# A change to a kernel

A Trainium2 kernel in Tile. Each change is traced through the code before it is run; then its result is given, and at the end why.

## The inputs

From the reference program:

~~~python
D_MODEL = 1024
BATCH = 1
SEQ = 512
DEPTH = 2
GRID_W = 64
HEAD_DIM = 64
A_HEADS = 8
A_KV_HEADS = 2
B_HEADS = 8
B_KV_HEADS = 2
C_HEADS = D_MODEL // HEAD_DIM
Q_BLOCK = 128
WINDOW = 128
NA_KH = 8
NA_KW = 16
MEM_TOKENS = 256
MEM_HEADS = 4
MEM_HEAD_DIM = D_MODEL // MEM_HEADS
D_FF = 256 * ((8 * D_MODEL // 3 + 255) // 256)
ROPE_THETA = 10000.0
LN_EPS = 1e-5
RMS_EPS = 1e-6
ALPHA = (2.0 * DEPTH) ** 0.25
BETA = (8.0 * DEPTH) ** -0.25
N_EVEN = (DEPTH + 1) // 2
N_ODD = DEPTH // 2
A_Q = A_HEADS * HEAD_DIM
A_KV = A_KV_HEADS * HEAD_DIM
B_Q = B_HEADS * HEAD_DIM
B_KV = B_KV_HEADS * HEAD_DIM
AB_IN = A_Q + 2 * A_KV + B_Q + 2 * B_KV
AB_OUT = (A_HEADS + B_HEADS) * HEAD_DIM
AB_SPLITS = [A_Q, A_Q + A_KV, A_Q + 2 * A_KV, A_Q + 2 * A_KV + B_Q, A_Q + 2 * A_KV + B_Q + B_KV]
C_WIDTH = C_HEADS * HEAD_DIM
kernel_name = "hybrid_axial_window_neighbourhood_encoder"
_drawn_inputs = setup_inputs
def setup_inputs(seed: int = 0) -> dict:
    key = jax.random.key(seed)
    ks = jax.random.split(key, 20)
    nrm = jax.random.normal
    f32 = jnp.float32
    d_sc = D_MODEL ** -0.5
    return {
        "x": nrm(ks[0], (BATCH, SEQ, D_MODEL), f32),
        "mem": nrm(ks[1], (BATCH, MEM_TOKENS, D_MODEL), f32),
        "ln_g": 1.0 + 0.02 * nrm(ks[2], (DEPTH, 4, D_MODEL), f32),
        "ln_b": 0.02 * nrm(ks[3], (DEPTH, 4, D_MODEL), f32),
        "ffn_w_gate": nrm(ks[4], (DEPTH, 2, D_MODEL, D_FF), f32) * d_sc,
        "ffn_w_up": nrm(ks[5], (DEPTH, 2, D_MODEL, D_FF), f32) * d_sc,
        "ffn_w_down": nrm(ks[6], (DEPTH, 2, D_FF, D_MODEL), f32) * (D_FF ** -0.5) * BETA,
        "ab_w_in": nrm(ks[7], (N_EVEN, D_MODEL, AB_IN), f32) * d_sc,
        "ab_w_out": nrm(ks[8], (N_EVEN, AB_OUT, D_MODEL), f32) * (AB_OUT ** -0.5) * BETA,
        "ab_q_gain": 1.0 + 0.02 * nrm(ks[9], (N_EVEN, HEAD_DIM), f32),
        "ab_k_gain": 1.0 + 0.02 * nrm(ks[10], (N_EVEN, HEAD_DIM), f32),
        "ab_sink": 0.5 * nrm(ks[11], (N_EVEN, B_HEADS), f32),
        "c_w_in": nrm(ks[12], (N_ODD, D_MODEL, 3 * C_WIDTH), f32) * d_sc,
        "c_w_out": nrm(ks[13], (N_ODD, C_WIDTH, D_MODEL), f32) * (C_WIDTH ** -0.5) * BETA,
        "c_rpb": 0.1 * nrm(ks[14], (N_ODD, C_HEADS, 2 * NA_KH - 1, 2 * NA_KW - 1), f32),
        "mem_w_q": nrm(ks[15], (DEPTH, D_MODEL, D_MODEL), f32) * d_sc,
        "mem_w_kv": nrm(ks[16], (DEPTH, D_MODEL, 2 * D_MODEL), f32) * d_sc,
        "mem_w_o": nrm(ks[17], (DEPTH, D_MODEL, D_MODEL), f32) * d_sc * BETA,
    }
def setup_inputs(seed=0):
    import zlib
    import numpy as np
    out = dict(_drawn_inputs(seed))
    spreads = {}
    factors = {'ab_q_gain': 8.0, 'ab_k_gain': 8.0, 'ab_sink': 8.0, 'c_rpb': 8.0}
    for name, (base, spread) in spreads.items():
        noise = np.random.default_rng([zlib.crc32(name.encode()), seed]).standard_normal(out[name].shape)
        drawn = base * np.exp(spread * noise) if base else spread * noise
        out[name] = __import__('jax').numpy.asarray(drawn.astype(out[name].dtype))
    for name, factor in factors.items():
        out[name] = (out[name] * factor).astype(out[name].dtype)
    return out
~~~

## The kernel

This version passes the check below. Parts that the changes do not touch are left out, as marked.

~~~python
import heapq
import math
from contextlib import ExitStack
import numpy as np
import concourse.bass as bass
import concourse.tile as tile
from concourse import mybir
from concourse._compat import with_exitstack
from concourse.masks import make_identity
F32 = mybir.dt.float32
F32R = mybir.dt.float32r
BF16 = mybir.dt.bfloat16
I32 = mybir.dt.int32
AF = mybir.ActivationFunctionType
ALU = mybir.AluOpType
AX = mybir.AxisListType
P = 128
ADDED = (2, 4)
D = 1024
S = 512
NT = S // P
KB = D // P
DFF = 2816
MEM = 256
GRID_W = 64
ROWS = S // GRID_W
ALPHA = 4.0 ** 0.25
LN_EPS = 1e-5
RMS_EPS = 1e-6
BIG = 1e30
C_BLOCKS = [(0, 24, 0), (8, 32, 1), (24, 32, 1), (40, 24, 2)]
BIAS_W = 32
BIAS_L, BIAS_R = 8, 8
class Op:
    __slots__ = ("engine", "ns", "call", "deps", "users", "wait", "ready", "end", "frees", "index", "rank", "dma")
class Space:
    def __init__(self, bufs):
        self.free = [0.0] * bufs
        self.queue = []
        self.next = 0
class Recorder:
    def __init__(self, graph, name):
        self.graph, self.name = graph, name
    def __getattr__(self, method):
        return lambda *args, **kw: self.graph.record(self.name, method, args, kw)
class Graph:
    LATENCY = {"tensor": 55.0, "vector": 36.0, "scalar": 36.0, "gpsimd": 85.0, "sync": 60.0}
    PATIENT = ("vector", "scalar")
    ENGINES = ("tensor", "vector", "scalar", "gpsimd", "sync")
    def __init__(self, tc):
        self.tc, self.nc = tc, tc.nc
        self.ops, self.spaces, self.tiles = [], {}, {}
        for e in self.ENGINES:
            setattr(self, e, Recorder(self, e))
        self.banks, self.after = None, None
    def tile(self, pool, shape, dtype, tag, name, bufs):
        space = self.spaces.setdefault(tag, Space(bufs))
        t = pool.tile(shape, dtype, tag=tag, name=name, bufs=bufs)
        key = t[:].tensor.name
        info = {"space": space, "users": set(), "log": [], "bank": pool is self.banks}
        self.tiles[key] = info
        space.queue.append(info)
        return t
    @staticmethod
    def extent(ap):
        dims = [list(d) for d in ap.ap]
        step = abs(dims[0][0]) or 1
        p0, lo = divmod(ap.offset, step)
        inner = [d for d in dims[1:] if d[1] > 1 and d[0] != 0]
        lo += sum(d[0] * (d[1] - 1) for d in inner if d[0] < 0)
        inner = sorted((abs(d[0]), d[1]) for d in inner)
        size = 1
        while inner and inner[0][0] <= size:
            size += inner[0][0] * (inner[0][1] - 1)
            inner.pop(0)
        runs = [lo]
        for stride, n in inner:
            runs = [r + stride * i for r in runs for i in range(n)]
        if len(runs) > 16:
            runs, size = [min(runs)], max(runs) + size - min(runs)
        return p0, p0 + dims[0][1], tuple((r, r + size) for r in sorted(runs))
    @staticmethod
    def cost(engine, method, out, ins, kw):
        n = 1
        for d in (out if method != "tensor_reduce" else ins[0]).ap[1:]:
            n *= d[1]
        wide = any(z.space == bass.MemoryType.PSUM for z in ins + [out]) if engine != "sync" else False
        if method == "dma_start":
            return max(n * out.ap[0][1] * 4 / 300.0, 600.0) if engine == "sync" else 600.0
        if engine == "tensor":
            return max((n + 32) / 2.4, 110)
        small = sum(1 for z in ins if z.ap[-1][1] == 1 and n > 1)
        if engine == "vector":
            if method in ("tensor_copy", "tensor_scalar") and not wide:
                n = n / 2
            return n / 0.96 + 152 + 60 * (small > 0) + 83 * ("accum_out" in kw)
        if engine == "scalar":
            return n / 1.2 + (165 if wide else 195) + 95 * small + 190 * ("accum_out" in kw)
        return n * {"tensor_scalar": 2.85, "memset": 0.9}.get(method, 2.2) + {"memset": 60}.get(method, 180)
    def record(self, engine, method, args, kw):
        kw = dict(kw)
        aps = [z for z in list(args) + list(kw.values()) if hasattr(z, "tensor")]
        outs = [kw[k] for k in ("out", "accum_out") if k in kw]
        if "out" not in kw:
            outs.insert(0, args[0])
# ... lines 106 to 113 left out
        if self.after and engine in self.after[1]:
            op.deps.add(self.after[0])
        for z, writes in [(z, False) for z in ins] + [(z, True) for z in outs]:
            info = self.tiles.get(z.tensor.name)
            if info is None:
                continue
            p0, p1, runs = self.extent(z)
            opens = writes and kw.get("start", False)
            keep = []
            for q, w, a0, a1, other in info["log"]:
# ... lines 124 to 135 left out
    def emit(self):
# ... lines 137 to 148 left out
        def release(op, t):
            op.ready = max(op.ready, t)
            op.wait -= 1
            if op.wait == 0:
                heapq.heappush(heaps[op.engine], (op.ready, op.rank, op.index, op))
        def grant(space):
            while space.next < len(space.queue) and space.free:
                info = space.queue[space.next]
                space.next += 1
                if info["users"]:
                    t = heapq.heappop(space.free)
                    for op in info["users"]:
                        release(op, t)
        def arrive(e):
            while heaps[e] and heaps[e][0][0] <= now[e]:
                _, rank, i, op = heapq.heappop(heaps[e])
                heapq.heappush(ready[e], (rank, i, op))
# ... lines 166 to 172 left out
        while done < len(self.ops):
# ... lines 174 to 199 left out
            now[e] = t + op.ns
            late = {"sync": 2600.0, "tensor": 165.0}.get(e, 5000.0 if op.dma else 0.0)
            end = now[e] + late
            done += 1
            for u in op.users:
                release(u, now[e] if e == u.engine and not op.dma else end + self.LATENCY[u.engine])
            touched = set()
            for info in op.frees:
                info["left"] -= 1
                info["at"] = max(info.get("at", 0.0), end)
                if info["left"] == 0:
                    heapq.heappush(info["space"].free, info["at"] + 60.0)
                    touched.add(info["space"])
            for space in touched:
                grant(space)
class Kernel:
    def __init__(self, ctx, tc, a, out):
        self.tc, self.a, self.out = tc, a, out
        self.nc = Graph(tc)
        pool = lambda name, bufs, **kw: ctx.enter_context(tc.tile_pool(name=name, bufs=bufs, **kw))
        self.cst = pool("cst", 1)
        self.big = pool("big", 1)
        self.t2p = pool("t2p", 1)
        self.slp = pool("slp", 1)
        self.sm = pool("sm", 8)
        self.psp = self.nc.banks = pool("psp", 8, space=bass.MemoryType.PSUM)
        self.dram = pool("dram", 1, space=bass.MemoryType.DRAM)
        self.n = 0
        self.keep = False
    def name(self, s):
        self.n += 1
        return f"{s}_{self.n}"
    BUFS = {"t2": 14, "slab": 31, "a": 3, "d": 2, "t": 3}
    def tile(self, pool, shape, dt, tag, bufs=None):
        return self.nc.tile(pool, shape, dt, tag, self.name(tag), bufs or self.BUFS.get(tag, 1))
    def t2(self, dt=F32R, shape=(P, 512)):
        return self.tile(self.t2p, list(shape), dt, "t2")
    def slab(self, dt=F32R, shape=(P, 1024)):
        return self.tile(self.slp, list(shape), dt, "slab")
    def pair(self):
        z = self.slab(F32R, (P, 2, 512))
        return z[:, 0, :], z[:, 1, :]
    def ps(self, tag):
        return self.tile(self.psp, [P, 512], F32, tag)
    def small(self, n, tag, bufs=8):
        return self.tile(self.sm, [P, n], F32, tag, bufs)
    def split(self, src, hi, lo, scale=None):
        nc = self.nc
        if scale is None:
            nc.scalar.copy(hi, src)
            nc.vector.tensor_tensor(out=lo, in0=src, in1=hi.bitcast(F32), op=ALU.subtract)
        else:
            nc.scalar.activation(hi, src, AF.Copy, scale=scale)
            nc.vector.scalar_tensor_tensor(
                out=lo, in0=src, scalar=scale, in1=hi.bitcast(F32), op0=ALU.mult, op1=ALU.subtract
            )
    def mm3(self, ps, st, mv, first, last, **kw):
        mm = self.nc.tensor.matmul
        mm(ps, st[0], mv[0], start=first, stop=False, **kw)
        mm(ps, st[0], mv[1], start=False, stop=False, **kw)
        mm(ps, st[1], mv[0], start=False, stop=last, **kw)
    def wide(self, raw, shape, added=False):
        nc = self.nc
        hi, lo = self.slab(F32R, (P, *shape)), self.slab(F32R, (P, *shape))
        nc.scalar.copy(hi, raw)
        if added:
            nc.scalar.activation(lo, raw, AF.Copy, scale=-1.0)
            nc.gpsimd.dma_start(out=lo, in_=raw, accum_op=ALU.add)
        else:
            nc.vector.tensor_tensor(out=lo, in0=raw, in1=hi.bitcast(F32), op=ALU.subtract)
        return hi, lo
    def weights(self, srcs, shape, added=False):
        raw = self.slab(F32, (P, *shape))
        for part, src in srcs:
            self.nc.sync.dma_start(out=part(raw), in_=src)
        return self.wide(raw, shape, added)
    def w_block(self, w, r0, nr, c0, nc_, added=False):
        src = w[r0 : r0 + nr * P, c0 : c0 + nc_].rearrange("(k p) f -> p k f", p=P)
        return self.weights([(lambda r: r, src)], (nr, nc_), added)
    def w_cols(self, w, c0, added=False):
        return [self.w_block(w, 512 * i, 4, c0, 256, added) for i in range(2)]
    def w_cols512(self, w, c0, added=False):
        return [self.w_block(w, 256 * i, 2, c0, 512, added) for i in range(4)]
    def w_rows(self, w, r0, c0=None, added=False):
        if c0 is not None:
            hi, lo = self.w_block(w, r0, 2, c0, 512, added)
            return [(hi[:, b], lo[:, b]) for b in range(2)]
        got = [self.w_block(w, r0 + P * b, 1, 0, D, added) for b in range(2)]
        return [(hi[:, 0], lo[:, 0]) for hi, lo in got]
    def w_rows_pairs(self, w, r0, c0=None, added=False):
        def block(b, n, cols):
            srcs = []
            for s in range(2):
                r = r0 + 256 * s + 64 * b
                srcs.append(
                    (lambda z, s=s: z[64 * s : 64 * s + 64], w[r : r + 64 * n, cols].rearrange("(b p) f -> p b f", p=64))
                )
            return self.weights(srcs, (n, cols.stop - cols.start), added)
        if c0 is None:
            return [(hi[:, 0], lo[:, 0]) for hi, lo in (block(b, 1, slice(0, D)) for b in range(2))]
        return block(0, 2, slice(c0, c0 + 512))
    def rsqrt(self, sums, n, tag, mean, eps):
        nc = self.nc
        y = self.small(n, tag + "y")
        nc.vector.tensor_scalar(y, sums, mean, eps, ALU.mult, ALU.add)
        nc.gpsimd.tensor_tensor(out=y, in0=y, in1=self.nhalf[:, :n], op=ALU.pow)
        return y
    def to_features(self, t):
# ... lines 308 to 310 left out
        for q in range(2):
# ... lines 312 to 317 left out
            if self.keep:
                if t % 2 == 0:
                    self.quarters[q, t // 2] = self.slab(F32, (P, 4, 256))
                nc.scalar.copy(self.quarters[q, t // 2][:, :, (t % 2) * P : (t % 2) * P + P], ps.rearrange("p (k n) -> p k n", k=4))
    def mix(self, dst, x, y, op, engine="vector"):
        getattr(self.nc, engine).tensor_tensor(out=dst, in0=x, in1=y, op=op)
        return dst
    def mixed_features(self):
        b, quarter = self.quarters, lambda: self.slab(F32, (P, 4, 256))
        t1 = self.mix(quarter(), b[0, 1], b[0, 0], ALU.subtract)
        t2 = self.mix(quarter(), b[1, 1], t1, ALU.subtract)
        part = lambda k, n: [z[:, 4 * k : 4 * k + 4, 256 * n : 256 * n + 256] for z in (self.xh, self.xl)]
        self.right = {1: part(0, 0), 2: part(1, 0), 3: part(1, 1)}
        self.right[6] = self.wide(t2, (4, 256))
        self.right[5] = self.wide(t1, (4, 256))
        t3 = self.mix(b[0, 1], b[1, 1], b[0, 1], ALU.subtract)
        self.right[7] = self.wide(t3, (4, 256))
        t4 = self.mix(b[1, 0], b[1, 0], t2, ALU.subtract)
        self.right[4] = part(0, 1)
        self.split(t4, *self.right[4])
    def xT(self, k, lo, hi):
        return self.xh[:, k, lo:hi], self.xl[:, k, lo:hi]
    def load_ln(self, i):
        got = []
        for name in ("ln_g", "ln_b"):
            z = self.slab(F32)
            self.nc.gpsimd.dma_start(out=z, in_=self.a[name][i : i + 1, :].broadcast_to([P, D]))
            got.append(z)
        return got
    def layer_norm(self, t, st, gb):
        nc = self.nc
        g, b = gb
        x = self.x[t]
        nmu = self.small(1, "nmu")
        nc.vector.tensor_scalar(nmu, st[:, 0:1], st[:, 1:2], -1.0 / D, ALU.add, ALU.mult)
        var = self.small(1, "var")
        nc.scalar.activation(self.junk, x, AF.Square, bias=nmu, scale=1.0, accum_out=var)
        y = self.slab(F32)
        nc.vector.scalar_tensor_tensor(out=y, in0=x, scalar=nmu, in1=g, op0=ALU.add, op1=ALU.mult)
        r = self.rsqrt(var, 1, "ln", 1.0 / D, LN_EPS / ALPHA**2)
        nc.vector.scalar_tensor_tensor(out=x, in0=y, scalar=r, in1=b, op0=ALU.mult, op1=ALU.add)
    def down_bank(self, acts, wts, t, h, coef, tag="d"):
        ps = self.ps(tag)
        for i, (act, w) in enumerate(zip(acts, wts)):
            self.mm3(ps, [z[:, t * P : (t + 1) * P] for z in act], w, i == 0, i == len(acts) - 1)
        v = self.x[t][:, h * 512 : (h + 1) * 512]
        self.nc.vector.scalar_tensor_tensor(out=v, in0=ps, scalar=coef, in1=v, op0=ALU.mult, op1=ALU.add)
    def down(self, acts, wts, coef, ln=None):
        nc = self.nc
        n = len(acts)
        for t in range(NT):
            st = self.small(2, "st") if ln else None
            for h in range(2):
                ps = self.ps("d")
                for i in range(n):
                    a = [z[:, t * P : (t + 1) * P] for z in acts[i]]
                    w = [z[:, h * 512 : (h + 1) * 512] for z in wts[i]]
                    self.mm3(ps, a, w, i == 0, i == n - 1)
                v = self.x[t][:, h * 512 : (h + 1) * 512]
                acc = {"accum_out": st[:, h : h + 1]} if ln else {}
                nc.vector.scalar_tensor_tensor(out=v, in0=ps, scalar=coef, in1=v, op0=ALU.mult, op1=ALU.add, **acc)
            if ln:
                self.layer_norm(t, st, ln["gb"])
                self.keep = ln["keep"]
                if ln["last"]:
                    dst = self.out.rearrange("(r c) d -> c r d", c=GRID_W)[16 * t : 16 * t + 16]
                    nc.sync.dma_start(out=dst, in_=self.x[t])
                else:
                    self.to_features(t)
    def project(self, w, b, ps, lo, hi):
        for k in range(KB):
            st = [z[:, k % 4, b * P : (b + 1) * P] for z in w[k // 4]]
            self.mm3(ps[:, lo:hi], st, self.xT(k, lo, hi), k == 0, k == KB - 1)
    def gated(self, pg, pu, n=512, dst=None):
        nc = self.nc
        sg = self.t2(F32)
        nc.scalar.activation(sg[:, :n], pg, AF.Silu)
        if dst is None:
            nc.vector.tensor_tensor(out=sg[:, :n], in0=pu, in1=sg[:, :n], op=ALU.mult)
        else:
            halves = lambda z: z[:, :n].rearrange("p (s n) -> p s n", s=2)
            nc.vector.tensor_tensor(out=dst, in0=halves(pu), in1=halves(sg), op=ALU.mult)
        return sg
# ... lines 401 to 429 left out
    def hidden(self, wg, wu, c0, dst):
        nc = self.nc
        w = {}
        for name, z, r in (("11", wg, 0), ("21", wu, 0), ("22", wu, 512), ("12", wg, 512)):
            w[name] = self.slab(F32, (P, 4, 256))
            nc.sync.dma_start(out=w[name], in_=z[r : r + 512, c0 : c0 + 256].rearrange("(k p) f -> p k f", p=P))
        shape, new = (4, 256), lambda: self.slab(F32, (P, 4, 256))
        left = {1: self.wide(w["11"], shape, 1 in ADDED)}
        s1 = self.mix(new(), w["21"], w["22"], ALU.add)
        left[2] = self.wide(w["12"], shape, 2 in ADDED)
        s2 = self.mix(new(), s1, w["11"], ALU.subtract)
        left[6] = self.wide(s2, shape, 6 in ADDED)
        left[5] = self.wide(s1, shape, 5 in ADDED)
        s3 = self.mix(w["21"], w["11"], w["21"], ALU.subtract)
        left[7] = self.wide(s3, shape, 7 in ADDED)
        s4 = self.mix(s2, w["12"], s2, ALU.subtract)
        left[3] = self.wide(s4, shape, 3 in ADDED)
        left[4] = self.wide(w["22"], shape, 4 in ADDED)
        def product(m, ps, first):
            for b in range(2):
                for k in range(4):
                    st = [z[:, k, b * P : (b + 1) * P] for z in left[m]]
                    mv = [z[:, k, :] for z in self.right[m]]
                    self.mm3(ps[:, b * 256 : b * 256 + 256], st, mv, first and b == k == 0, k == 3, skip_group_check=True)
        pa, pb, pc = self.ps("a"), self.ps("a"), self.ps("a")
        v, u, y = (self.t2(F32) for _ in range(3))
        flat = lambda z: z.rearrange("p b n -> p (b n)")
        product(1, pa, True)
# ... lines 458 to 474 left out
    def split_pair(self, z):
        hi, lo = self.pair()
        if len(z.shape) == 3:
            self.split(z, *(y.rearrange("p (s n) -> p s n", s=z.shape[1]) for y in (hi, lo)))
        else:
            self.split(z, hi, lo)
        return hi, lo
    def down_fast(self, h1, h2, w, r1, r2, coef, u2):
# ... lines 483 to 486 left out
        def mix(dst, x, y, op):
            nc.vector.tensor_tensor(out=dst, in0=x, in1=y, op=op)
            return dst
        bs = {}
        for name, r, c in (("11", r1, 0), ("12", r1, 512), ("22", r2, 512), ("21", r2, 0)):
            z = self.slab(F32, (P, 2, 512))
            nc.sync.dma_start(out=z, in_=w[r : r + 256, c : c + 512].rearrange("(b p) f -> p b f", p=P))
            bs[name] = z
        wide = lambda z: self.wide(z, (2, 512))
        left, right = {}, {}
        left[1] = self.split_pair(a11)
        right[1] = wide(bs["11"])
        t1 = mix(self.slab(F32, (P, 2, 512)), bs["12"], bs["11"], ALU.subtract)
        t2 = mix(self.slab(F32, (P, 2, 512)), bs["22"], t1, ALU.subtract)
        t3 = mix(bs["12"], bs["22"], bs["12"], ALU.subtract)
        s1 = mix(self.t2(F32), a21, a22, ALU.add)
        s2 = mix(self.t2(F32), s1, a11, ALU.subtract)
        left[6], right[6] = self.split_pair(s2), wide(t2)
        hh, hl = wide(h2.rearrange("p s b n -> p s (b n)"))
        left[2], left[4] = (hh[:, 0], hl[:, 0]), (hh[:, 1], hl[:, 1])
        right[2] = wide(bs["21"])
        t4 = mix(bs["21"], bs["21"], t2, ALU.subtract)
        left[5], right[5] = self.split_pair(s1), wide(t1)
        s3 = mix(self.t2(F32), a11, a21, ALU.subtract)
        left[7], right[7] = self.split_pair(s3), wide(t3)
        s4 = mix(self.t2(F32), a12, s2, ALU.subtract)
        left[3], right[3] = self.split_pair(s4), wide(bs["22"])
        right[4] = wide(t4)
# ... lines 515 to 517 left out
        if first:
            u2 = self.slab(F32, (P, 2, 512))
        into = {
            1: lambda b: u2[:, b], 6: lambda b: u2[:, b], 2: lambda b: x[b][:, n1], 5: lambda b: x[2 + b][:, n2],
# ... lines 522 to 524 left out
        for m, tag in ((1, "d"), (6, "t"), (2, 1), (5, "t"), (7, "d"), (3, 5), (4, 7)):
            for b in range(2):
# ... lines 527 to 533 left out
                if m == 1 and first:
                    nc.scalar.activation(v, ps, AF.Copy, scale=coef)
                else:
                    nc.vector.scalar_tensor_tensor(out=v, in0=ps, scalar=coef, in1=v, op0=ALU.mult, op1=ALU.add)
        return u2
    def ffn(self, i, ln_i, last, aside=None):
        nc = self.nc
        wg, wu, wd = (self.a[n][i] for n in ("ffn_w_gate", "ffn_w_up", "ffn_w_down"))
        coef, u2 = 0.5 / ALPHA, None
        for g in range(4):
            h1, h2 = (self.slab(F32, (P, 2, 2, 256)) for _ in range(2))
            if g == 0:
                self.ffn_by_tokens(wg, wu, i == 0, h1)
                self.mixed_features()
            else:
                self.hidden(wg, wu, 256 * g, h1)
            self.hidden(wg, wu, 1024 + 256 * g, h2)
            u2 = self.down_fast(h1, h2, wd, 256 * g, 1024 + 256 * g, coef, u2)
            if g == 0 and aside:
                nc.after = [op for op in nc.ops if op.dma][-1], {"sync"}
                aside()
                nc.after = None
        for t, h in ((0, 1), (2, 0), (2, 1), (1, 1), (3, 0), (3, 1)):
            v = self.x[t][:, h * 512 : (h + 1) * 512]
            nc.gpsimd.tensor_tensor(out=v, in0=v, in1=u2[:, t % 2], op=ALU.add)
        acts, ws = [], []
        for g in range(8, 11):
            both = self.hidden(wg, wu, 256 * g, self.slab(F32, (P, 2, 2, 256)))
            acts += [self.split_pair(both[:, :, b]) for b in range(2)]
            if g == 9:
                continue
            rows = [8] if g == 8 else [9, 10]
            gb = self.load_ln(ln_i) if g == 10 else None
            ws = [z for r in rows for z in self.w_rows(wd, 256 * r)]
            self.down(acts, ws, coef, {"gb": gb, "last": last, "keep": i == 1} if g == 10 else None)
            acts = []
    def transposed(self, parts):
        ps = self.ps("t")
        for lo, n, src in parts:
            self.nc.tensor.transpose(ps[:, lo : lo + n], src, self.ident[:n, :n])
        return ps
    def split_t2(self, ps, lo=0, hi=512, scale=None):
        h, l = self.pair()
        self.split(ps[:, lo:hi], h[:, lo:hi], l[:, lo:hi], scale)
        return h, l
    def normalise(self, u, r, on_vector):
        if on_vector and u.shape[1] > 256:
            return self.nc.vector.tensor_scalar(u, u, r, None, ALU.mult)
        engine = self.nc.vector if on_vector else self.nc.gpsimd
        engine.tensor_tensor(out=u, in0=u, in1=r.broadcast_to(list(u.shape)), op=ALU.mult)
    def softmax(self, u, rows, mn, lo, n, sums=None, on_vector=False):
        nc = self.nc
        l = self.small(1, "l")
        nc.scalar.activation(u[:rows, :n], sums if sums is not None else u[:rows, :n], AF.Exp, bias=mn[:rows], scale=-1.0, accum_out=l[:rows])
        nc.vector.reciprocal(l[:rows], l[:rows])
        self.normalise(u[:rows, lo:n], l[:rows], on_vector)
    def rope(self, src, n_heads, tab, t, dst):
# ... lines 591 to 593 left out
        c = cs[:, 0:1, :].broadcast_to([P, n_heads, 64])
        tmp = self.t2(F32)
        sv = src.rearrange("p (h d) -> p h d", d=64)
        tv = tmp[:, :w].rearrange("p (h d) -> p h d", d=64)
        for half in range(2):
# ... lines 599 to 601 left out
            )
        m = self.t2(F32)
        mv = m[:, :w].rearrange("p (h d) -> p h d", d=64)
        nc.vector.tensor_tensor(out=mv, in0=sv, in1=c, op=ALU.mult)
# ... lines 606 to 608 left out
    def rms(self, ps, n_heads):
        nc = self.nc
        w = n_heads * 64
        sq = self.t2(F32)
        nc.scalar.activation(sq[:, :w], ps, AF.Square)
        sums = self.small(8, "rh")[:, :n_heads]
        nc.vector.tensor_reduce(out=sums, in_=sq[:, :w].rearrange("p (h d) -> p h d", d=64), axis=AX.X, op=ALU.add)
        r = self.rsqrt(sums, n_heads, f"rms{n_heads}", 1.0 / 64, RMS_EPS)
# ... lines 617 to 623 left out
    def padded(self):
        tiles = [self.slab(F32R, (P, NT, 2, P)) for _ in range(2)]
        for z in tiles:
            self.nc.gpsimd.memset(z.bitcast(F32), 0.0)
        return tiles
    def mixer_ab(self, ln_i, last):
        nc, a = self.nc, self.a
        w_in, w_out = a["ab_w_in"], a["ab_w_out"]
        room = []
        def halves():
            if not room:
                z = self.slab(F32, (P, 2, 512))
                room.extend([z[:, 0, :], z[:, 1, :]])
            return room.pop(0)
        nc.after = [op for op in nc.ops if op.engine == "sync"][-1], {"sync"}
        tabs = {}
        for name, gain in (("q", "ab_q_gain"), ("k", "ab_k_gain"), ("b", None)):
            tab = halves()
            tab = tab.rearrange("p (t d) -> p t d", t=NT)
            src = a["rope_1d"] if gain is None else a["rope_2d"]
            for t in range(NT):
                nc.sync.dma_start(out=tab[:, t, :], in_=src.rearrange("(r c) d -> c r d", c=GRID_W)[16 * t : 16 * t + 16])
            if gain:
                gn = self.small(128, "gain", 1)
                nc.sync.dma_start(out=gn[:, 0:64], in_=a[gain][0:1, :].broadcast_to([P, 64]))
                for h in range(2):
                    nc.sync.dma_start(
                        out=gn[:, 64 + 32 * h : 96 + 32 * h],
                        in_=a[gain][0:1, 32 - 32 * h : 64 - 32 * h].broadcast_to([P, 32]),
                    )
                for t in range(NT):
                    nc.gpsimd.tensor_tensor(out=tab[:, t, :], in0=tab[:, t, :], in1=gn, op=ALU.mult)
            tabs[name] = tab
        nsink = self.small(8, "nsink", 1)
        nc.sync.dma_start(out=nsink, in_=a["ab_sink"][0:1, :].broadcast_to([P, 8]))
        nc.vector.tensor_scalar(nsink, nsink, -1.0, None, ALU.mult)
        nc.after = None
        def proj(ps, t, w, ks=range(KB)):
            for k in ks:
                st = self.xT(k, t * P, (t + 1) * P)
                mv = [z[:, k % 2, :] for z in w[k // 2]]
                self.mm3(ps, st, mv, k == 0, k == KB - 1)
            return ps
        def pairs(z, s=None):
            v = z.rearrange("p (pr s d) -> p s pr d", s=2, d=64)
            return v if s is None else v[:, s]
        def value(src, vp, t, n=1):
            dst = []
            for z in vp:
                v = z[:, t].rearrange("p v c -> p (v c)")
                dst.append(bass.AP(v.tensor, v.offset, [list(v.ap[0]), [256, n], [192, 2], [1, 64]]))
            self.split(src.rearrange("p (t v c) -> p t v c", t=n, v=2), *dst)
        def by_rows(z, natural):
            return z.rearrange("p (c r) -> p r c", r=ROWS) if natural else z
        def queries(tiles, pr, natural):
            ps = self.transposed([(t * P, P, tiles[t][:, pr * P : (pr + 1) * P]) for t in range(NT)])
            both = self.pair()
            for s, z in enumerate(both):
                own, other = slice(64 * s, 64 * s + 64), slice(64 - 64 * s, 128 - 64 * s)
                shape = lambda y: y.rearrange("p (r c) -> p r c", r=ROWS) if natural else y
                src = by_rows(ps[own], natural)
                nc.scalar.activation(shape(z[own]), src, AF.Copy, scale=-0.125)
                nc.vector.scalar_tensor_tensor(
                    out=shape(z[other]), in0=src, scalar=-0.125, in1=shape(z[own].bitcast(F32)), op0=ALU.mult, op1=ALU.subtract
                )
            return both
        def keys(tile_, natural):
            got = []
            for s in range(2):
                ps = self.transposed([(t * P, P, tile_[:, t, s].rearrange("p c d -> p (c d)")) for t in range(NT)])
                both = self.pair()
                shape = lambda y: y.rearrange("p (r c) -> p r c", r=ROWS) if natural else y
                self.split(by_rows(ps, natural), *(shape(z) for z in both))
                got.append(both)
            return got
        w0, w1 = self.w_cols512(w_in, 0), self.w_cols512(w_in, 512)
        qa, qb, va = [halves() for _ in range(NT)], [halves() for _ in range(NT)], self.padded()
        ka, kb = (self.slab(F32, (P, NT, 2, 2, 64)) for _ in range(2))
        for cg, t in ((0, 0), (0, 1), (0, 2), (1, 0), (0, 3), (1, 1), (1, 2), (1, 3)):
            ps = proj(self.ps("a"), t, w1 if cg else w0)
# ... lines 704 to 710 left out
        def scores(q, k, t, lo, n):
            ps = self.ps("a")
            for i in range(2):
                nc.tensor.matmul(ps[:, :n], q[:, t * P : (t + 1) * P], k[i][:, lo : lo + n], start=i == 0, stop=i == 1)
            return ps
        def weights_a(pr, s):
            if s == 0:
                q[0] = queries(qa, pr, False)
            p = {}
            for t in range(NT):
                ps = scores(q[0][s], kA[s], t, 0, S)
                mn = self.small(1, "mn")
                nc.vector.tensor_reduce(out=mn, in_=ps, axis=AX.X, op=ALU.min)
                u = self.t2(F32)
                self.softmax(u, P, mn, 0, S, sums=ps, on_vector=t == 0)
                for kk in range(NT):
                    p[t, kk] = u[:, kk * P : (kk + 1) * P]
            return p
        def weights_b(pr, s):
            if s == 0:
                q[0] = queries(qb, pr, True)
            p = {}
            for t in range(NT):
                b0, b1 = max(t - 1, 0), min(t + 2, NT)
                n = (b1 - b0) * P
                ps = scores(q[0][s], kB[s], t, b0 * P, n)
                u = self.t2(F32)
                head = nsink[:, s * 4 + pr : s * 4 + pr + 1]
                nc.gpsimd.tensor_copy(u[:, 0:1], head)
                mn = self.small(1, "mn")
                m0 = (b0 - t + 1) * P
                nc.vector.tensor_tensor_reduce(
                    out=u[:, 1 : 1 + n], in0=ps[:, :n], in1=self.band[:, m0 : m0 + n], scale=1.0, scalar=head,
                    op0=ALU.add, op1=ALU.min, accum_out=mn,
                )
                self.softmax(u, P, mn, 1, 1 + n)
                for kk in range(b0, b1):
                    p[t, kk] = u[:, 1 + (kk - b0) * P : 1 + (kk - b0 + 1) * P]
            return p
        def turned(p):
            got = []
            for kk in range(NT):
                ts = [t for t in range(NT) if (t, kk) in p]
                pt = self.transposed([(t * P, P, p[t, kk]) for t in ts])
                lo, hi = ts[0] * P, (ts[-1] + 1) * P
                got.append((lo, hi, [z[:, lo:hi] for z in self.split_t2(pt, lo, hi)]))
            return got
        def attend(po, s, pts, vp):
            for kk, (lo, hi, pt) in enumerate(pts):
                v = [z[:, kk, s, :] for z in vp]
                self.mm3(po[:, lo:hi], v, pt, s == 0 and kk == 0, s == 1 and kk == NT - 1, skip_group_check=True)
        w2 = self.w_cols512(w_in, 1024)
        vt, vt_, qb_ = self.t2(F32), [], {}
        def last_columns(t, half):
            if half == 0:
                qb_[t] = self.ps("d")
            ps = proj(qb_[t], t, w2, range(4 * half, 4 * half + 4))
            if half == 1:
                self.rope(ps[:, 0:256], 4, tabs["b"], t, pairs(qb[t], 1))
                self.rope(ps[:, 256:384], 2, tabs["b"], t, kb[:, t])
                nc.scalar.copy(vt[:, t * P : (t + 1) * P], ps[:, 384:512])
        def values_turned():
            ps = self.transposed([(t * P, P, vt[:, t * P : (t + 1) * P]) for t in range(NT)])
            vt_.append(self.t2(F32))
            nc.scalar.copy(vt_[0].rearrange("p (r c) -> p r c", r=ROWS), by_rows(ps, True))
        def values_b():
            value(self.transposed([(t * P, P, vt_[0][:, t * P : (t + 1) * P]) for t in range(NT)]), vb, 0, NT)
        def share(h, t):
            self.down_bank(acts[:4], [[z[:, b] for z in wa[h][b0]] for b0 in range(2) for b in range(2)], t, h, 1.0 / ALPHA)
        def half_rows(h):
            wa[h] = [self.w_rows_pairs(w_out, 128 * b, 512 * h) for b in range(2)]
# ... lines 782 to 797 left out
        for n, (f, v, pr, s) in enumerate(heads):
# ... lines 799 to 804 left out
            if s == 1:
                if n < 8:
                    acts.append(self.split_t2(po))
                else:
# ... lines 809 to 812 left out
                    acts.append((h, l))
            for g in aside.get(n, []):
                g()
        gb = self.load_ln(ln_i)
        ws = [z for b in range(2) for z in self.w_rows_pairs(w_out, 512 + 128 * b)]
        self.down(acts[4:], ws, 1.0 / ALPHA, {"gb": gb, "last": last, "keep": False})
    def bias_tables(self):
        g = self.a["rpb_g"]
        row = ROWS * (BIAS_L + BIAS_R + 31)
        self.bias = []
        for head in range(16):
            z = self.tile(self.dram, [P, BIAS_W * ROWS], F32, f"bias{head}")
            src = bass.AP(g.tensor, g.offset + head * ROWS * row + 15 * ROWS, [[row, ROWS], [-ROWS, 16], [1, BIAS_W * ROWS]])
            self.nc.sync.dma_start(out=z.rearrange("(c r) f -> r c f", r=ROWS), in_=src)
            self.bias.append(z)
    def mixer_c(self, ln_i, last):
        nc, a = self.nc, self.a
        w_in, w_out = a["c_w_in"], a["c_w_out"]
        ends = [self.slab(F32R, (P, KB, P)) for _ in range(2)]
        def values(grp, t):
            if t == 0:
                wv[0] = self.w_cols(w_in, 2 * D + 256 * grp)
                vp[grp] = [self.slab(F32R, (P, 2, 4, 2, 64)) for _ in range(2)]
                if grp == 0:
                    for dst, lo in ((slice(64, 128), 0), (slice(0, 64), 448)):
# ... lines 838 to 846 left out
        def queries(pair, first=False):
# ... lines 848 to 850 left out
            for lo, hi in [(0, 128), (128, 256), (256, 512)] if first else [(0, 512)]:
                self.project(wq[0], pair % 2, ps, lo, hi)
            parts = self.t2(), self.t2()
            self.split(ps, *parts, scale=-0.125)
            qs[pair] = self.pair()
            for s, z in enumerate(qs[pair]):
                for i, part in enumerate(parts):
                    nc.sync.dma_start(
                        out=z[64 * i : 64 * i + 64].bitcast(F32), in_=part[64 * s : 64 * s + 64].bitcast(F32)
                    )
        def keys(pair, first=False):
# ... lines 862 to 864 left out
            for lo, hi in [(0, 256), (256, 512)] if first else [(0, 512)]:
                self.project(wk[0], pair % 2, ps, lo, hi)
            parts = self.t2(), self.t2()
            self.split(ps, *parts)
            ks[pair] = [self.pair() for _ in range(2)]
            for s, both in enumerate(ks[pair]):
                for z, part in zip(both, parts):
                    for i in range(2):
                        nc.sync.dma_start(
                        out=z[64 * i : 64 * i + 64].bitcast(F32), in_=part[64 * s : 64 * s + 64].bitcast(F32)
                    )
        def biases(pair):
            table, inner = self.t2(F32), self.t2(F32)
            got = []
            for s in range(2):
                tab = table[:, s * 256 : s * 256 + 256]
                nc.gpsimd.dma_start(out=tab, in_=self.bias[2 * pair + s])
                outer = self.t2(F32)
                dst = [outer[:, 0:192], inner[:, s * 256 : s * 256 + 256], outer[:, 192:384]]
                for i, off in enumerate((64, 0, 0)):
# ... lines 885 to 893 left out
        def weights_of(pair):
            got = []
            for q, k, table in zip(qs.pop(pair), ks.pop(pair), biases(pair)):
                both = [self.t2(F32), self.t2(F32)]
                nc.gpsimd.memset(both[0][:, 0:64], 0.0)
                nc.gpsimd.memset(both[1][:, 448:512], 0.0)
                l = self.small(4, "l4")
                us = []
                for t, (kc, w, kind) in enumerate(C_BLOCKS):
# ... lines 903 to 921 left out
        def turned(us):
            pts = []
            for u in us:
                part = lambda t, j: u[t][:, j * P : (j + 1) * P]
                banks = [
                    [part(0, 1), part(1, 0), part(1, 1), part(2, 0)],
                    [part(2, 1), part(3, 0), part(0, 0), part(3, 1)],
                ]
                got = [self.split_t2(self.transposed([(i * P, P, z) for i, z in enumerate(bank)])) for bank in banks]
                pts.append(got)
            return pts
        def attend(pts, pair):
            pos = [self.ps("d") for _ in range(2)]
            for s, po in enumerate(pos):
                for j in range(4):
                    dst = po[:, j * P : j * P + 256] if j < 3 else po.rearrange("p (c n) -> p c n", c=4)[:, 0:4:3]
                    v = vp[pair // 2][j // 2][:, j % 2, 2 * (pair % 2) + s].rearrange("p z c -> p (z c)")
                    for i, z in enumerate(pts[s][j // 2]):
# ... lines 940 to 943 left out
                        )
            o = self.t2(F32)
            for s, po in enumerate(pos):
                y = o[64 * s : 64 * s + 64]
# ... lines 948 to 950 left out
        def share(n):
            h, t = divmod(n, 4)
            if t == 0:
                wo[h] = [z for r in range(2) for z in self.w_rows(w_out, 256 * r, 512 * h)]
            self.down_bank(acts[:4], wo[h], t, h, 1.0 / ALPHA, "a")
# ... lines 956 to 986 left out
    def memory_turned(self):
        raw = [self.slab(F32) for _ in range(2)]
        for m, z in enumerate(raw):
            self.nc.sync.dma_start(out=z, in_=self.a["mem"][m * P : (m + 1) * P])
        self.mt = []
        for kk in range(4):
            ps = self.transposed(
                [(j * 256 + m * P, P, raw[m][:, (2 * kk + j) * P : (2 * kk + j + 1) * P]) for j in range(2) for m in range(2)]
            )
            self.mt.append(self.split_t2(ps))
    def memory(self, i, ln_i, last):
# ... lines 998 to 1000 left out
        memT = lambda k, lo, hi: [z[:, (k % 2) * 256 + lo : (k % 2) * 256 + hi] for z in mt[k // 2]]
        def project(head):
            wk, wv = self.w_cols(w_kv, 256 * head), self.w_cols(w_kv, D + 256 * head)
            ps = self.ps("a")
            for b in range(2):
# ... lines 1006 to 1016 left out
            v = self.split_t2(ps)
            wq = self.w_cols(w_q, 256 * head)
            q = []
            for b in range(2):
                ps = self.ps("a")
                for lo, hi in [(0, 256), (256, 512)] if head == 0 else [(0, 512)]:
                    self.project(wq, b, ps, lo, hi)
                q.append(self.split_t2(ps, scale=-1.0 / 16))
            return kt, v, q
        def weights_of(kt, q):
            p = []
            for tt in range(2):
                ps = self.ps("a")
                for j in range(2):
                    t = 2 * tt + j
                    for b in range(2):
# ... lines 1033 to 1038 left out
                        )
                mn = self.small(2, "mn2")
                nc.vector.tensor_reduce(out=mn, in_=ps.rearrange("p (j m) -> p j m", j=2), axis=AX.X, op=ALU.min)
                u = self.t2(F32)
                for j in range(2):
                    c = slice(j * 256, j * 256 + 256)
# ... lines 1045 to 1050 left out
                pt = self.transposed(
                    [(t * P, P, p[t // 2][:, (t % 2) * 256 + kb * P : (t % 2) * 256 + (kb + 1) * P]) for t in range(NT)]
                )
                pts.append(self.split_t2(pt))
            got = []
            for db in range(2):
                po = self.ps("d")
                for kb in range(2):
                    c = kb * 256 + db * P
                    self.mm3(po, [z[:, c : c + P] for z in v], pts[kb], kb == 0, kb == 1)
                got.append(self.split_t2(po))
            return got
        acts = []
        kt, v, q = project(0)
        for head in range(4):
            p, now = weights_of(kt, q), v
            if head < 3:
                kt, v, q = project(head + 1)
            else:
                self.down(acts[:4], self.w_rows(w_o, 0) + self.w_rows(w_o, 256), 1.0 / ALPHA)
            acts += attend(p, now)
        gb = self.load_ln(ln_i)
        self.down(acts[4:], self.w_rows(w_o, 512) + self.w_rows(w_o, 768), 1.0 / ALPHA, {"gb": gb, "last": last, "keep": True})
    def load_x(self, t):
        src = self.a["x"].rearrange("(r c) d -> c r d", c=GRID_W)[16 * t : 16 * t + 16]
        self.nc.sync.dma_start(out=self.x[t], in_=src)
    def masks(self):
        self.band = self.tile(self.cst, [P, 384], F32, "band")
        self.nc.sync.dma_start(out=self.band, in_=self.a["band"])
        self.near = self.tile(self.cst, [P, 3, 32], F32, "near")
        self.nc.sync.dma_start(out=self.near, in_=self.a["near"])
    def run(self, phases=8):
        nc, a = self.nc, self.a
        self.ident = self.tile(self.cst, [P, P], F32, "ident")
        make_identity(self.tc.nc, self.ident)
        self.xh = self.tile(self.big, [P, KB, S], F32R, "xh")
        self.xl = self.tile(self.big, [P, KB, S], F32R, "xl")
        self.x = []
        for t in range(NT):
            self.x.append(self.tile(self.big, [P, D], F32, f"x{t}"))
        self.nhalf = self.tile(self.cst, [P, 8], F32, "nhalf")
        nc.gpsimd.memset(self.nhalf, -0.5)
        self.junk = self.tile(self.cst, [P, D], BF16, "junk")
        steps = [
            lambda last: self.ffn(0, 0, last, self.masks),
            lambda last: self.mixer_ab(1, last),
            lambda last: self.memory(0, 2, last),
            lambda last: self.ffn(1, 3, last, self.bias_tables),
            lambda last: self.ffn(2, 4, last),
            lambda last: self.mixer_c(5, last),
            lambda last: self.memory(1, 6, last),
            lambda last: self.ffn(3, 7, last),
        ]
        for i in range(phases):
            steps[i](i == phases - 1)
        nc.emit()
@with_exitstack
def tile_encoder(ctx: ExitStack, tc: tile.TileContext, a: dict, out: bass.AP, phases=8):
    Kernel(ctx, tc, a, out).run(phases)
def _rope(pos, dim):
    inv = np.float32(10000.0) ** (-np.arange(0, dim, 2, dtype=np.float32) / np.float32(dim))
    return pos[:, None] * inv[None, :]
def _table(ang):
    c, s = np.cos(ang.astype(np.float64)), np.sin(ang.astype(np.float64))
    return np.concatenate([c, c, -s, s], axis=1).astype(np.float32)
def _constants():
    n = np.arange(S)
    row, col = (n // GRID_W).astype(np.float32), (n % GRID_W).astype(np.float32)
    two = np.concatenate([_rope(row, 32), _rope(col, 32)], axis=1)
    q, k = np.arange(P)[:, None], np.arange(384)[None, :] - P
    band = np.where(np.abs(k - q) <= 128, 0.0, BIG).astype(np.float32)
    near = np.full((P, 3, 32), BIG, np.float32)
    for i, (qc, kc) in enumerate([(0, 0), (16, 8), (48, 40)]):
# ... lines 1124 to 1126 left out
        near[:, i, :] = np.where((key >= start[:, None]) & (key < start[:, None] + 16), 0.0, BIG)
    return {"rope_2d": _table(two), "rope_1d": _table(_rope(n.astype(np.float32), 64)), "band": band, "near": near}
def _layout(inputs):
    v = {k: np.ascontiguousarray(np.asarray(z)) for k, z in inputs.items()}
# ... lines 1131 to 1153 left out
def kernel(**inputs):
    import concourse.bacc as bacc
    from concourse.bass_utils import run_bass_kernel_spmd
    arrays = _layout(inputs)
    nc = bacc.Bacc("TRN2", target_bir_lowering=False, num_devices=1)
    a = {k: nc.dram_tensor(k, v.shape, mybir.dt.from_np(v.dtype), kind="ExternalInput").ap() for k, v in arrays.items()}
    out = nc.dram_tensor("out", (S, D), F32, kind="ExternalOutput").ap()
    with tile.TileContext(nc) as tc:
        tile_encoder(tc, a, out)
    r = run_bass_kernel_spmd(nc, [arrays], core_ids=[0])
    return r.results[0]["out"].reshape(1, S, D)
~~~

## The check

Each version is built for the chip and then run in the instruction-level simulator with its race detector on. The run must end, and the outputs must be finite and agree with the reference within bounds. A version can fail by a data race, a semaphore race, a deadlock, NaN or inf, wrong values, a read of memory that it has not written, or a refusal by the build. The simulator fills memory that was never written with NaN and refuses most reads of bytes that still belong to an earlier tile. Tile gives a tile its slot at its first write; tiles of one tag take their slots in the order in which the code first writes them, while other ready work may be reordered; a deadlock over slots is found when the kernel is built.

## Change 1, to the kernel above

~~~diff
--- before.py
+++ after.py
@@ -55,7 +55,7 @@
         self.banks, self.after = None, None
     def tile(self, pool, shape, dtype, tag, name, bufs):
         space = self.spaces.setdefault(tag, Space(bufs))
-        t = pool.tile(shape, dtype, tag=tag, name=name, bufs=bufs)
+        t = pool.tile(shape, dtype, tag=tag, name=name, bufs=min(bufs,{'t2':14,'slab':31,'a':3,'d':2,'t':3}.get(tag,bufs)))
         key = t[:].tensor.name
         info = {"space": space, "users": set(), "log": [], "bank": pool is self.banks}
         self.tiles[key] = info
@@ -229,7 +229,7 @@
     def name(self, s):
         self.n += 1
         return f"{s}_{self.n}"
-    BUFS = {"t2": 14, "slab": 31, "a": 3, "d": 2, "t": 3}
+    BUFS = {"t2": 24, "slab": 50, "a": 5, "d": 4, "t": 5}
     def tile(self, pool, shape, dt, tag, bufs=None):
         return self.nc.tile(pool, shape, dt, tag, self.name(tag), bufs or self.BUFS.get(tag, 1))
     def t2(self, dt=F32R, shape=(P, 512)):
~~~

### Trace

1. Hunks.
 - `Graph.tile`: the argument to `pool.tile` becomes `min(bufs, {...}.get(tag, bufs))`, capping real slots at t2 14, slab 31, a 3, d 2, t 3. `Space(bufs)` on the line above still takes the uncapped number.
 - `BUFS`: becomes t2 24, slab 50, a 5, d 4, t 5. It feeds both `Space` and, through the cap, the pool.

2. Does memory grow? `min(50, 31)` is 31, `min(24, 14)` is 14, and PSUM stays 3 + 2 + 3 = 8 banks. Tags absent from the dict keep their own count. The real layout is the old one, so no space refusal arises.

3. What does the larger number alter? `Space.__init__` sets `self.free = [0.0] * bufs`. `grant` hands out slots while `space.free` is non-empty, calling `release(op, t)` for every user of a granted tile. `emit` then fixes the order in which instructions are issued. Part of `emit` is left out, but the printed end books slots back only through `heapq.heappush(info["space"].free, ...)` once `info["left"] == 0`. The order is therefore planned with up to 50 slabs live, and real slots number 31.

4. Could that bring a race or stale data? Dependencies come from `record` and from Tile's own tracking, with Tile holding a first write until a slot is released. Order changes, the data dependencies do not. No data race, semaphore race or unwritten read follows from the printed lines.

5. Is an over-long plan harmless, merely waiting? Before the change, the plan never held more than 31 slabs, so at each planned first write a real slot could be had using work planned earlier. Afterwards that guarantee is gone. Tiles of one tag take slots in emitted first-write order. If 31 slabs are held by tiles whose last users need a slab written later in that order, nothing can move. Reordering of other ready work does not help.

6. PSUM first: two d tiles opened and a third planned before the first's reader. If the matmuls of the first bank are emitted ahead of the third's first write, they can proceed while it waits, and the vector reader can then free the bank. The simple case then closes. Inverted first-write order among four planned d banks stays possible, undecided without the full `emit`.

7. Slab at the end of `ffn(0, ...)`, g = 10. `acts` holds two pairs from g = 9 and two from g = 10: 4 slabs. `rows = [9, 10]` makes `w_rows` return 4 hi/lo pairs: 8 slabs. `load_ln` holds 2. Total 14 while `down` runs. `layer_norm` then needs `y = self.slab(F32)` for each t; its first write waits for both banks of that t and for the statistics.

8. What may be planned ahead of that `y`? `mixer_ab` creates one slab for the first two table halves and another for the third, then `w0` and `w1`: four blocks each, hi and lo, 16 slabs, with a raw slab passing through each. `padded` adds 2 by memset. None needs the layer norm's result; the weight loads need only a slot and the sync queue.

9. Count: 14 + 16 = 30, with table slabs 32, with `padded` 34, plus any raw. The plan allows 50, so these fit beside the reserved `y` tiles and can be emitted before the first `y`. In the pool only 31 exist.

10. Can the held ones be freed? `w0` and `w1` are read by `proj`, which reads `self.xT`, the features that `to_features` writes after `layer_norm` in `down`, for the new x. That needs `y`. The 8 `ws`, the 4 acts and `gb` serve all four t; t = 0's `y` must come before t = 0 is normalised, and `gb` stays held through t = 3. Finishing all of `down`'s matmuls could release acts and `ws`, which might break this cycle: banks d are freed by the residual add, not by `y`. That returns 12 slots, so this instance is likely to deadlock if prefetch also fills those 12; the 50-slot window reaches on to qa/qb, ka/kb and `w2`, though of these only `w2` (8 hi/lo plus raws) is independent of the features.

11. After release: 2 + 16 + 2 + 2 + 8 = 30 held plus raws in flight, against 31, with `y` still to come. The margin is about one slab. The same pattern recurs at each of the seven boundaries, at `memory` with its `w_cols` blocks, and for t2 at 24 planned against 14.

12. Weighing: memory and synchronisation close by the cap and by Tile. What remains is planned lifetimes exceeding real slots by 19 slabs and 10 t2, with in-order first writes and prefetched weights that cannot be consumed until a later slab is written. The exact order rests partly on unprinted lines of `emit`, so the cycle is likely rather than proven. The forecast is a slot deadlock found while building.

Verdict before the run: it deadlocks (chance of passing: 20 in 100).

### Result

The version deadlocked.

~~~text
DeadlockException: Deadlock detected!
Tile t_120_198 (needed by I-4501, InstMatmult from kernel.py::112) is waiting for a slot of tag 't' of pool 'psp' (bufs=3); all of that tag's slots are held by t_119_197, t_121_199, t_122_200.
Tile slab_100_178 (needed by I-4504, InstTensorTensor from kernel.py::112) is waiting for a slot of tag 'slab' of pool 'slp' (bufs=31); all of that tag's slots are held by slab_101_179, slab_102_180, slab_103_181, slab_104_182, slab_108_186, slab_10_88, slab_112_190, slab_114_192, slab_116_194, slab_11_89, slab_129_207, slab_130_208, slab_131_209, slab_132_210, slab_133_211, slab_136_214, slab_137_215, slab_53_131, slab_54_132, slab_55_133, slab_56_134, slab_57_135, slab_58_136, slab_86_164, slab_87_165, slab_88_166, slab_92_170, slab_96_174, slab_97_175, slab_98_176, slab_99_177.
If the tiles on a line above must be live at the same time, raise bufs= for their tag or give some of them another tag.
  line 1161, in kernel: with tile.TileContext(nc) as tc:
~~~

## Why change 1 failed

Another version passed the same check. Against the failing version (the hunks that bear on the fault; 7 others are left out):

~~~diff
--- before.py
+++ after.py
@@ -55,7 +55,7 @@
         self.banks, self.after = None, None
     def tile(self, pool, shape, dtype, tag, name, bufs):
         space = self.spaces.setdefault(tag, Space(bufs))
-        t = pool.tile(shape, dtype, tag=tag, name=name, bufs=min(bufs,{'t2':14,'slab':31,'a':3,'d':2,'t':3}.get(tag,bufs)))
+        t = pool.tile(shape, dtype, tag=tag, name=name, bufs=bufs)
         key = t[:].tensor.name
         info = {"space": space, "users": set(), "log": [], "bank": pool is self.banks}
         self.tiles[key] = info
@@ -229,7 +229,7 @@
     def name(self, s):
         self.n += 1
         return f"{s}_{self.n}"
-    BUFS = {"t2": 24, "slab": 50, "a": 5, "d": 4, "t": 5}
+    BUFS = {"t2": 8, "slab": 35, "u": 5, "d": 3}
     def tile(self, pool, shape, dt, tag, bufs=None):
         return self.nc.tile(pool, shape, dt, tag, self.name(tag), bufs or self.BUFS.get(tag, 1))
     def t2(self, dt=F32R, shape=(P, 512)):
~~~

`Space(bufs)` plans the emission order with the raised `BUFS` ("slab": 50, "t": 5, "t2": 24), while `pool.tile` receives `min(bufs, ...)`, so the pool has only 31 slab and 3 t slots. In the plan, `grant` releases a tile's users while `space.free` is non-empty, so up to 19 more slabs and 2 more t banks may be live than exist. First writes of one tag take slots in the emitted order, so a tile planned early can hold a real slot that one needed sooner must have.

The message shows it: slab_100_178 waits with all 31 slab slots held, and t_120_198 waits with t_119_197, t_121_199 and t_122_200 holding all three banks. t_121 and t_122 are numbered later than the waiting t_120, yet hold slots, as slab_101 to slab_104 do against slab_100. Likely each tag's holders wait on the other tag's tile; the message does not print those edges.

The repair passes `bufs=bufs`, so the planner and the pool use one number again. That is the cure; the new `BUFS` values (slab 35, t2 8, and 5 + 3 banks for "u" and "d") give a plan the pool can honour. The rule comes from the code and the message.

On a chip. The build stops while the instructions are being ordered, so no program exists and nothing reaches a chip.

The trace in hindsight. The forecast was right, and step 5 decided it: plan and pool count different slots. Its instance was not the reported one: steps 7 to 11 build a cycle around `y` in the layer norm, whereas the message stops at a t bank fed by a matmul and a slab written by an InstTensorTensor. `name` numbers the tiles as they are created, so slab_10 and slab_11, still held, are `h1` and `h2` of the first group of the first `ffn`: the build stopped there, long before the layer norm.

Step 6 tests the d tag only, and the message names t.

Steps 6, 10 and 11 leaned on the unprinted part of `emit`. The result settles that the mismatch is fatal; the d-bank doubt stays open.

To carry over. Where a kernel orders its own instructions against a model of the slots, check that the model and the pool are given the same count for every tag; a model larger than the pool lets later tiles take slots that earlier ones still need.
